# A change to a kernel

A Trainium2 kernel in raw Bass. Each change is traced through the code before it is run; then its result is given, and at the end why.

## The inputs

From the reference program:

~~~python
D_MODEL = 1024
BATCH = 1
SEQ = 512
DEPTH = 1
HEAD_DIM = 64
MIX_WIDTH = D_MODEL
ATTN_WIDTH = MIX_WIDTH // 2
ATTN_Q_HEADS = ATTN_WIDTH // HEAD_DIM
ATTN_KV_HEADS = 2
KV_WIDTH = ATTN_KV_HEADS * HEAD_DIM
WINDOW = 128
ATTN_BLOCK = 128
RWKV_WIDTH = MIX_WIDTH // 4
RWKV_HEADS = RWKV_WIDTH // HEAD_DIM
DECAY_LORA = 64
ICLR_LORA = 64
RWKV_LN_EPS = 64e-5
GLA_VAL_WIDTH = MIX_WIDTH // 4
GLA_HEADS = 4
GLA_VAL_DIM = GLA_VAL_WIDTH // GLA_HEADS
GLA_KEY_WIDTH = GLA_VAL_WIDTH // 2
GLA_KEY_DIM = GLA_KEY_WIDTH // GLA_HEADS
GLA_GATE_LORA = 16
GLA_GATE_NORMALIZER = 16.0
GLA_CHUNK = 64
IN_SPLITS = (ATTN_WIDTH, KV_WIDTH, KV_WIDTH, ATTN_WIDTH,
             3 * RWKV_WIDTH, RWKV_WIDTH,
             GLA_KEY_WIDTH, GLA_KEY_WIDTH, GLA_VAL_WIDTH, GLA_VAL_WIDTH)
IN_WIDTH = 2 * ATTN_WIDTH + 2 * KV_WIDTH + 4 * RWKV_WIDTH + 2 * GLA_KEY_WIDTH + 2 * GLA_VAL_WIDTH
NORM_EPS = 1e-6
DEPTH_2 = 2
N_META = 16
BLOCK_Q = 128
ROPE_THETA = 10000.0
RMS_EPS = 1e-6
def setup_inputs(seed=0):
    out = dict(first_inputs(seed))
    for name, value in second_inputs(seed + 1).items():
        if name != "x":
            out[name + "_2"] = value
    return out
def setup_inputs(seed=0):
    import zlib
    import numpy as np
    out = dict(_drawn_inputs(seed))
    spreads = {}
    factors = {'attn_sinks': 4.357,
     'rwkv_mu_w': 8.0,
     'rwkv_a0': 4.001,
     'rwkv_k_k': 5.165,
     'rwkv_k_a': 2.887,
     'rwkv_ln_w': 3.394,
     'rwkv_ln_b': 4.687,
     'gla_gk_b': 3.448,
     'gla_norm_w': 3.373,
     'da_lambda_q1_2': 8.0,
     'da_subln_2': 3.265,
     'dsa_norm_2': 4.327,
     'dsa_idx_k_norm_2': 5.623,
     'ffn_norm_2': 2.877,
     'ffn_conv_b_2': 2.923}
    for name, (base, spread) in spreads.items():
        noise = np.random.default_rng([zlib.crc32(name.encode()), seed]).standard_normal(out[name].shape)
        drawn = base * np.exp(spread * noise) if base else spread * noise
        out[name] = __import__('jax').numpy.asarray(drawn.astype(out[name].dtype))
    for name, factor in factors.items():
        out[name] = (out[name] * factor).astype(out[name].dtype)
    return out
~~~

## The kernel

This version passes the check below. Parts that the changes do not touch are left out, as marked.

~~~python
import math
from contextlib import ExitStack
import numpy as np
from concourse import mybir
P = 128
D = 1024
KT = D // P
T1 = 512
META = 16
T2 = T1 + META
HALF = T2 // 2
KEEP = META - 4
TK = T2 - KEEP
HALF_K = TK // 2
# ... lines 15 to 21 stand in the diff
COLUMNS = [
# ... lines 23 to 36 left out
N_OUT = 8
N_DA = 24
N_DSA = 31
N_UP = 2 * FT
N_DOWN = 3 * KT
S_IN1 = N_ADA
S_SPLIT = S_IN1 + 1
RING1 = RING // 2
S_OUT1 = S_IN1 + N_IN1
S_DA = S_OUT1 + N_OUT
# ... lines 47 to 49 left out
S_DSA = S_DOWN0 + N_DOWN
S_DSAO = S_DSA + N_DSA
S_UP1 = S_DSAO + N_OUT
S_DOWN1 = S_UP1 + N_UP
N_SLOTS = S_DOWN1 + N_DOWN
def build(nc, ins, out_t):
# ... lines 56 to 62 left out
    def sb(name, shape, dt=F32):
        return ctx.enter_context(nc.sbuf_tensor(name, shape, dt))
    def sem(name):
        return ctx.enter_context(nc.semaphore(name))
# ... lines 67 to 78 left out
    psum = ctx.enter_context(nc.psum_tensor("banks", [P, 8, 512], F32))
# ... lines 80 to 162 left out
    g_cols = cg.take(16)
# ... lines 164 to 195 left out
    r_mt = r_n[:, 0, :, :]
# ... lines 197 to 214 left out
    class Overlay:
        def __init__(self):
            self.at = 0
        def take(self, name, at, dims):
            if at > self.at:
                rounded.enter_context(nc.sbuf_tensor("ahead_of_" + name, [P, at - self.at], F32))
            self.at = at + int(np.prod(dims))
            return rounded.enter_context(nc.sbuf_tensor(name, [P, *dims], F32R))
# ... lines 223 to 226 left out
    ring_r = over.take("ring_r", ARENA + RING1 * KT * P, (RING1, KT * P))
# ... lines 228 to 236 stand in the diff
    hn_hi_flat, hn_lo_flat = (x.rearrange("p k t -> p (k t)") for x in (hn_hi, hn_lo))
    second = ExitStack()
    arena2 = second.enter_context(nc.sbuf_tensor("arena2", [P, ARENA2], F32))
# ... lines 240 to 246 left out
    vch_at = cb.at
# ... lines 248 to 271 left out
    qlast = pt.rearrange("p a b -> p (a b)")[:, 0:8 * 32].rearrange("p (k m) -> p k m", k=8)
# ... lines 273 to 275 left out
    second.close()
    heads_out = ExitStack()
    heads_out.enter_context(nc.sbuf_tensor("ahead_of_o_lo", [P, 2 * T2], F32))
    o_lo = heads_out.enter_context(nc.sbuf_tensor("o_lo", [P, KT, T2], F32R))
# ... lines 280 to 289 stand in the diff
    a_lo = third.enter_context(nc.sbuf_tensor("a_lo", [P, FT, T2], F32R))
    u_in = third.enter_context(nc.sbuf_tensor("u_in", [P, 4, T2 + 2], F32))
    u_c = third.enter_context(nc.sbuf_tensor("u_c", [P, 4, T2], F32))
    third.close()
# ... lines 294 to 298 left out
        return prob_flat[:, j, :]
# ... lines 300 to 317 stand in the diff
    block = ctx.enter_context(nc.Block())
    def bank(b, n=T1):
        return psum[:, b, 0:n]
    def pair(g, parts=P):
        return psum[0:parts, 2 * (g % 3):2 * (g % 3) + 2, 0:HALF]
# ... lines 323 to 359 left out
    def items(v, i):
        return v[:, 8 * i:8 * i + 8]
    def eye64(n):
        return rmask[:, 256:320].rearrange("p (a m) -> p a m", a=1).to_broadcast([P, n, 64])
# ... lines 364 to 382 left out
    G_WI, G_QI, G_Q, G_K, G_V = 2, 3, 7, 15, 23
# ... lines 384 to 408 left out
    def item_bank(hd):
        return 6 + DA_ITEMS.index(hd) % 2
    def unit_cols(hd):
        first = DA_UNITS.index((hd, 0))
# ... lines 413 to 415 left out
    LAST_AT = [v for v, (p, n) in enumerate(DSA_UNITS) if p is None]
    def values_done(v):
        return DA_N + v + 1 + sum(x <= v for x in LAST_AT)
    def outputs_done(v):
        return len(DA_ITEMS) + v + 1 + sum(x <= v for x in LAST_AT)
# ... lines 421 to 437 stand in the diff
    def square_sum(v):
# ... lines 439 to 442 left out
        return prob1(1 + k % 2) if v == 2 else sq[:, k % 2, :]
# ... lines 444 to 450 stand in the diff
        OUTPUT = ((META, T2),)
        def both(g, w, x, j, k, first, last, parts=ALL):
            for a, (lo, hi) in enumerate(parts):
                o = psum[:, 2 * (g % 3) + a, 0:hi - lo]
                mm(o, w[0][:, j, :], x[0][:, k, lo:hi], start=first, stop=False)
                mm(o, w[0][:, j, :], x[1][:, k, lo:hi], start=False, stop=False)
                ins_ = mm(o, w[1][:, j, :], x[0][:, k, lo:hi], start=False, stop=last)
            return ins_
        def norm_sum(v, parts=ALL):
            pe.wait_ge(S["sq_used"], (KT - 1) * (v - 1))
# ... lines 461 to 463 left out
        def project(s0, groups, v, free, after=None, parts=ALL, between=None):
# ... lines 465 to 487 left out
        def dsa_attention():
# ... lines 489 to 514 left out
            def values(v):
                p, n = DSA_UNITS[v]
                if v == 0:
                    pe.wait_ge(S["v_tok"], 16)
                pe.wait_ge(S["a_pt"], DA_N + v + 1)
                if v >= 2:
                    pe.wait_ge(S["a_o"], outputs_done(v - 2))
                if p is None:
                    for j, (_, kj) in enumerate(TILES):
                        for g in range(4):
                            e = (4 * n + g) * P
                            last = mm(psum[32 * g:32 * g + 32, 6 + v % 2, 0:P], pt2[0:kj, v % 2, j // 4, j % 4 * P + 32 * g:j % 4 * P + 32 * g + 32],
                                      vtok[0:kj, j, e:e + P], start=j == 0, stop=j == 4)
                else:
                    for j in range(n + 1):
                        for c in range(2):
                            e = p * P + 64 * c
                            last = mm(psum[64 * c:64 * c + 64, 6 + v % 2, 0:P], vtok[:, j, e:e + 64], pt2[:, v % 2, c, j * P:(j + 1) * P],
                                      start=j == 0, stop=j == n)
                last.then_inc(S["a_pv"], 1)
# ... lines 535 to 549 left out
        def da_attention():
# ... lines 551 to 585 left out
            def values(v):
                hd, n = DA_UNITS[v]
                pe.wait_ge(S["a_pt"], v + 1)
                item = DA_ITEMS.index(hd)
                if n in (0, 4) and item >= 2:
                    pe.wait_ge(S["a_o"], item - 1)
                if hd is None:
                    for j, (_, kj) in enumerate(TILES):
                        for g in range(4):
                            r = slice(32 * g, 32 * g + 32)
                            w = pt[:, v % 2, j * P + 32 * g:j * P + 32 * g + 32] if j < 4 else pt_last[0:16, r]
                            last = mm(psum[r, item_bank(hd), 0:2 * P], w, vtok[0:kj, j, 2 * g * P:2 * (g + 1) * P], start=j == 0, stop=j == 4)
                else:
                    for j in range(n + 1):
                        last = mm(psum[:, item_bank(hd), n * P:(n + 1) * P], pt[:, v % 2, j * P:(j + 1) * P], vtok[:, j, hd * P:(hd + 1) * P],
                                  start=j == 0, stop=j == n)
                last.then_inc(S["a_pv"], 1)
# ... lines 603 to 637 left out
        def residual(s0, base, first_free, parts=ALL, first=0):
# ... lines 639 to 651 left out
        def ffn(i, v, s_up, s_down, base, up_parts=ALL, down_parts=ALL):
# ... lines 653 to 754 left out
        project(S_DSA, range(N_DSA), 4, dsa_free, dsa_after, between=index_scores)
# ... lines 756 to 770 left out
        for a in range(2):
            o = psum[:, 2 * ((KT - 1) % 3) + a, 0:T1 // 2]
            for k in range(FT):
                if a == 0 and k % 8 == 0:
                    w.append(slot(N_SLOTS - 3 + k // 8))
# ... lines 776 to 780 left out
            last.then_inc(S["slot_used"], 1)
# ... lines 782 to 803 stand in the diff
        if n < S_DA:
            act.wait_ge(S["slot_used"], n - SPLIT + 1 if n >= S_SPLIT + SPLIT else S_IN1)
# ... lines 806 to 815 stand in the diff
# ... lines 816 to 818 left out
        A(stat2[:, 6:7], ones[:, 0:1], ACT.Sqrt)
# ... lines 820 to 826 stand in the diff
                A(hn_hi[:, k, t], h[:, k, t], ACT.Identity, scale=gain(k)).then_inc(S["x_hi"], 1)
            if k >= 3:
                act.wait_ge(S["sq_used"], (KT - 1) * (v - 2) + k - 2)
            A(square(v, k)[:, t], h[:, k, t], ACT.Square).then_inc(S["norm_sq"], 1)
        def norm_root(v):
            act.wait_ge(S["norm_var"], v + 1)
            A(rs[:, tokens(v)], rs[:, tokens(v)], ACT.Sqrt).then_inc(S["norm_std"], 1)
        def residual(v, s0, parts, base, gain=None, groups=KT):
            for g in range(groups):
                for part in range(parts):
                    ahead(s0 + parts * g + part)
                act.wait_ge(S["res_done"], base + g + 1)
# ... lines 839 to 850 left out
        def output_high(j, base, func=ACT.Copy, **kw):
# ... lines 852 to 941 left out
        def ffn(i, v, s_up):
# ... lines 943 to 946 left out
            for g in range(N_UP):
# ... lines 948 to 953 left out
                elif g:
# ... lines 955 to 962 left out
# ... lines 963 to 970 stand in the diff
# ... lines 971 to 973 left out
        for g in range(16, N_DA):
            ahead(S_DA + g)
        da_attention()
        residual(3, S_DAO, 1, 0, lambda k: col("ffn_norm", k))
        act.dma_start(cosT, ins["cosT"]).then_inc(S["rope_in"], 16)
        act.dma_start(sinT, ins["sinT"]).then_inc(S["rope_in"], 16)
# ... lines 980 to 985 stand in the diff
        act.wait_ge(S["once_dve"], 4)
        A(k_inv, k_inv, ACT.Sqrt).then_inc(S["once_act"], 1)
        for g in range(2, N_DSA):
            ahead(S_DSA + g)
            for u in range(*IDX_AT.get(g + 1, (0, 0))):
                act.wait_ge(S["i_sc"], u + 1)
                for c in range(2):
                    if u >= 2:
                        act.wait_ge(S["i_acc"], 2 * (u - 2) + c + 1)
                    A(idx_relu(u, c), idx_bank(u, c), ACT.Relu, scale=0.125).then_inc(S["i_relu"], 1)
# ... lines 996 to 1003 left out
        residual(5, S_DSAO, 1, 16, lambda k: col("ffn_norm", 8 + k))
# ... lines 1005 to 1011 stand in the diff
        for a in range(2):
            act.wait_ge(S["res_done"], 24 + KT + a)
            A(square(6, KT - 1)[:, END[a]], h[:, KT - 1, END[a]], ACT.Square).then_inc(S["norm_sq"], 1)
            if a == 0:
                act.wait_ge(S["norm_var"], 7)
                A(rs[:, END[0]], rs[:, END[0]], ACT.Sqrt).then_inc(S["norm_std"], 1)
        act.wait_ge(S["norm_var"], 8)
        A(rs[:, END[1]], rs[:, END[1]], ACT.Sqrt).then_inc(S["norm_std"], 1)
    def weight_low(ve, n):
        ve.wait_ge(S["w_hi_done"], n - S_SPLIT + 1)
# ... lines 1022 to 1033 stand in the diff
                ve.wait_ge(S["x_hi"], KT * v + k + 1)
                V.scalar_tensor_tensor(out=hn_lo[:, k, t], in0=h[:, k, t], scalar=gain(k), in1=hn_hi[:, k, t].bitcast(F32),
                                       op0=ALU.mult, op1=ALU.subtract).then_inc(S["hn_ready"], 1)
            if k:
                ve.wait_ge(S["norm_sq"], KT * v + k + 1)
# ... lines 1039 to 1045 stand in the diff
                V.tensor_scalar(halves(r), psum[:, 6:8, 0:HALF], 1.0 / D, EPS, ALU.mult, ALU.add).then_inc(S["norm_var"], 1)
            elif v == 5:
# ... lines 1048 to 1055 stand in the diff
            st.did(V.tensor_tensor(cosT, cosT, rs[:, :], ALU.mult))
            st.link(V.tensor_tensor(sinT, sinT, rs[:, :], ALU.mult))
        def tables_times(f):
            st.did(V.tensor_scalar(cosT, cosT, f, None, ALU.mult))
# ... lines 1060 to 1068 stand in the diff
            a, b = pair(g), pair(g + 1)
            V.tensor_tensor(halves(rope_t(i, 0)), a, cos2, ALU.mult)
# ... lines 1071 to 1082 stand in the diff
                V.tensor_copy(vtok[0:16, 4, j * P:(j + 1) * P], psum[0:16, 7, 0:P]).then_inc(S["v_tok"], 1)
# ... lines 1084 to 1091 stand in the diff
        def low_half(out, src, hi, gain):
            if gain is None:
                return V.tensor_tensor(out, src, hi.bitcast(F32), ALU.subtract)
            return V.scalar_tensor_tensor(out=out, in0=src, scalar=gain, in1=hi.bitcast(F32), op0=ALU.mult, op1=ALU.subtract)
        def output_low(j, base, gain=None):
            ve.wait_ge(S["o_hi"], base + j + 1)
            low_half(o_lo[:, j, 0:4 * P], turned(j), o_hi[:, j, 0:4 * P], gain).then_inc(S["o_split"], 1)
        def last_low(layer, gain=None):
            ve.wait_ge(S["o_last_hi"], layer + 1)
            low_half(o_lo[:, :, 4 * P:T2], turned_last(), o_hi[:, :, 4 * P:T2], gain).then_inc(S["o_last"], 1)
        def da_attention():
# ... lines 1103 to 1147 left out
            def scale(hd):
# ... lines 1149 to 1187 left out
        def dsa_attention():
            def soft(v):
# ... lines 1190 to 1193 left out
                if p is None:
                    V.tensor_tensor_reduce(out=halves(dsa_prob(v, 0)), in0=psum[:, 2 * (v % 2):2 * (v % 2) + 2, 0:HALF], in1=halves(sel[:, 3, :]),
                                           scale=-0.125, scalar=BIG, op0=ALU.add, op1=ALU.min, accum_out=stat[:, v % 4, 0:1]).then_inc(S["a_max"], 2)
# ... lines 1197 to 1231 left out
            for v in range(N + 2):
# ... lines 1233 to 1238 left out
                if v >= 2:
# ... lines 1240 to 1250 stand in the diff
                elif v == 5:
# ... lines 1252 to 1263 stand in the diff
                ve.wait_ge(S["a_hi_done"], FT * i + m + 1)
                V.tensor_tensor(a_lo[:, m, t], u_c[:, (2 * m + 1) % 4, t], a_hi[:, m, t].bitcast(F32), ALU.subtract).then_inc(S["a_ready"], 1)
            for g in range(N_UP):
                n = N_UP * i + g
                ve.wait_ge(S["slot_used"], s_up + g + 1)
                if i == 0:
# ... lines 1270 to 1279 stand in the diff
                u = u_in[:, g % 4, :]
# ... lines 1281 to 1283 left out
                if g % 2:
                    ve.wait_ge(S["silu_done"], (n + 1) // 2)
                    ve.wait_ge(S["conv_done"], n + 1)
                    V.tensor_tensor(c, u_c[:, (g - 1) % 4, t], c, ALU.mult).then_inc(S["prod_done"], 1)
                elif g:
# ... lines 1289 to 1298 stand in the diff
        for g in range(KT + 2):
# ... lines 1300 to 1306 left out
        ve.wait_ge(S["once_act"], 1)
# ... lines 1308 to 1314 stand in the diff
        for i in range(8):
# ... lines 1316 to 1326 stand in the diff
        V.tensor_scalar(halves(k_other), pair(1), col("idx_norm", 1), col("half_sign"), ALU.mult, ALU.mult).then_inc(S["once_dve"], 1)
        st.link(V.tensor_tensor(k_rs, rs[:, :], rs[:, :], ALU.mult))
        ve.wait_ge(S["once_pe"], 2)
        st.link(V.scalar_tensor_tensor(out=halves(k_inv), in0=psum[:, 6:8, 0:HALF], scalar=1.0 / P, in1=halves(k_rs), op0=ALU.mult, op1=ALU.mult))
        V.tensor_scalar(k_inv, k_inv, EPS, None, ALU.add).then_inc(S["once_dve"], 1)
        scale_tables()
        ve.wait_ge(S["slot_used"], S_DSA + G_WI + 1)
        V.tensor_tensor(halves(wch), pair(G_WI), rs2, ALU.mult).then_inc(S["once_dve"], 1)
        ve.wait_ge(S["once_act"], 3)
        st.link(V.reciprocal(k_inv, k_inv))
# ... lines 1337 to 1344 left out
            last = V.tensor_scalar(wtok[0:w, n - 1, :], psum[0:w, 6, (n - 1) * P:(n - 1) * P + 8], 8.0 ** -0.5, None, ALU.mult)
# ... lines 1346 to 1352 stand in the diff
            x = sel[0:w, n - 1, META:keys(n)]
# ... lines 1354 to 1377 left out
        taken = 0
# ... lines 1379 to 1385 stand in the diff
                        r = slice(64 * c, 64 * c + 64)
                        last = V.tensor_copy(qlast[r, :, 16 * c:16 * c + 16], qs[r, :, 4 * P:T2])
# ... lines 1388 to 1397 left out
        for j in range(8):
            ve.wait_ge(S["slot_used"], S_DSA + G_V + j + 1)
# ... lines 1400 to 1402 left out
            rounds_between(j)
# ... lines 1404 to 1410 stand in the diff
            V.tensor_tensor(h[:, last, END[a]], h[:, last, END[a]], psum[:, 2 * (last % 3) + a, 0:T1 // 2], ALU.add).then_inc(S["res_done"], 1)
        def last_squares(a):
            ve.wait_ge(S["norm_sq"], KT * 7 + a)
            ve.wait_ge(S["sq_used"], last * 4 + last - 1)
            V.tensor_tensor(square_sum(6)[:, END[a]], square_sum(6)[:, END[a]], square(6, last)[:, END[a]], ALU.add).then_inc(S["sq_used"], 1)
        def last_variance(a):
            ve.wait_ge(S["norm_sum"], 7 + a)
            V.tensor_scalar(rs[:, END[a]], psum[:, 6 + a, 0:T1 // 2], 1.0 / D, EPS, ALU.mult, ALU.add).then_inc(S["norm_var"], 1)
        def last_inverse(a):
            ve.wait_ge(S["norm_std"], 7 + a)
            V.reciprocal(rs[:, END[a]], rs[:, END[a]]).then_inc(S["final_done"], 1)
# ... lines 1422 to 1426 left out
                    V.tensor_tensor(h[:, k, END[a]], h[:, k, END[a]], rs[:, END[a]], ALU.mult).then_inc(S["final_done"], 1)
# ... lines 1428 to 1441 left out
    def _(sp):
# ... lines 1443 to 1465 left out
        sp.dma_start(alibi, ins["alibi"]).then_inc(S["tables_in"], 16)
        for n in range(S_IN1 + 6, S_IN1 + 10):
            refill(n)
        sp.dma_start(h[:, :, 0:META], ins["metaT"]).then_inc(S["meta_in"], 16)
        for dst, name in ((bones, "bones"), (causalf[:, :], "causalf"), (rmask[:, :], "rmask"),
                          (lvlmask[:, :, :], "lvlmask"), (glamask[:, :, :], "glamask"), (diagmask[:, :], "diagmask"), (gblock[:, :], "gblock"),
                          (reset64[:, :], "reset64"), (reset128[:, :], "reset128")):
            sp.dma_start(dst, ins[name]).then_inc(S["consts_in"], 16)
        for n in range(S_IN1 + 10, S_DA):
            refill(n)
            j = n - S_IN1 - 20
            if 0 <= j < N_GATE:
# ... lines 1478 to 1484 stand in the diff
                m = 4 * ((i - 8) % 2 if i < 10 else (i - 10) % 4) + r
                dst = (qi_sb if i < 10 else qs if i < 14 else kz)[:, m // 2, :]
# ... lines 1487 to 1500 stand in the diff
        for a in range(2):
            for k in range(0, KT, 4 - 2 * a):
                store(a, k, k + 4 - 2 * a)
        sp.wait_ge(S["out_stored"], 16 * 6)
    @block.tensor
    def _(pe):
# ... lines 1507 to 1510 left out
        def split_slot(n):
            pe.wait_ge(*split_of(n))
# ... lines 1513 to 1548 left out
        def in1(item, g, between=None):
# ... lines 1550 to 1586 left out
        def s1_scores(u):
            n, g = units[u]
            lo = max(0, n - 1) * P
# ... lines 1590 to 1629 left out
        for g in range(12, N_IN1):
            def between(k, at=8 * (g - 12)):
# ... lines 1632 to 1641 left out
        def spread_columns(out, src):
            for n in range(4):
                for s in range(2):
                    last = mm(out[64 * s:64 * s + 64, n * P:(n + 1) * P], src[:, 2 * n + s:2 * n + s + 1].to_broadcast([P, 64]), ident[:, :],
                              start=True, stop=True)
            return last
# ... lines 1648 to 1730 left out
        pe.wait_ge(S["r_inputs"], 6)
# ... lines 1732 to 1739 stand in the diff
        pe.wait_ge(S["g_done"], 2)
# ... lines 1741 to 1802 left out
        for i in range(2):
# ... lines 1804 to 1807 left out
            last.then_inc(S["r_ups"], 1)
            pe.wait_ge(S["r_wtsb"], i + 1)
# ... lines 1810 to 1812 left out
            last.then_inc(S["r_mps"], 1)
        for i in range(2):
            pe.wait_ge(S["r_usb"], i + 1)
# ... lines 1816 to 1818 left out
                last = both_heads(lambda s: r_out(i, 2, c, s), r_tok[:, m, 2, :], r_tok[:, m, 3, :], start=False)
# ... lines 1820 to 1826 stand in the diff
                pe.wait_ge(S["r_ssb"], i + 1 if c == 1 else r_last(i, c - 1))
                both_heads(lambda s: r_out(i, 1 if c % 2 else 3, 0, s), r_mt[:, m, :], r_s[:, m, :]).then_inc(S["r_sps"], 1)
        for i in range(2):
            pe.wait_ge(S["r_ssb"], r_last(i, 6))
# ... lines 1831 to 1833 left out
            last.then_inc(S["r_dps"], 1)
        for i in range(2):
            pe.wait_ge(S["r_dsb"], i + 1)
# ... lines 1837 to 1870 left out
            g.tensor_tensor(g_half(e, lv, 0), edge, b[:, :, 0:1 << lv], ALU.subtract).then_inc(S["g_diff"], 1)
# ... lines 1872 to 1895 left out
    def _(act):
        A = nc.scalar.activation
# ... lines 1898 to 1927 left out
        def ahead(g):
            act.wait_ge(S["slot_used"], S_IN1 + g + 1)
            weight_high(act, S_IN1 + g + SPLIT)
# ... lines 1931 to 2023 left out
        A(r_dec, sg, ACT.Copy, scale=-math.exp(-0.5)).then_inc(S["r_pointwise"], 1)
# ... lines 2025 to 2033 left out
        A(r_cols[:, 0:16], r_cols[:, 0:16], ACT.Sqrt).then_inc(S["r_pointwise"], 1)
        act.wait_ge(S["r_inputs"], 3)
        A(r_e[:, E_DEC], r_dec, ACT.Exp).then_inc(S["r_pointwise"], 1)
        for c in range(4):
            act.wait_ge(S["g_ops"], c + 1)
            A(g_o[:, 0:2, c * P:(c + 1) * P], psum[:, c % 2, 0:2 * P].rearrange("p (j t) -> p j t", j=2), ACT.Copy).then_inc(S["g_ost"], 1)
        act.wait_ge(S["g_ost"], 4)
        for j in range(2):
# ... lines 2042 to 2048 stand in the diff
            A(r_tok[:, m:m + 2, :, :], psum[:, 4 * (k % 2) + 3, :].rearrange("p (u q m) -> p u q m", u=2, q=4), ACT.Copy).then_inc(S["r_toksb"], 1)
        def r_copy(dst, i, b, **kw):
            return A(items(dst, i), r_bank(i, b).rearrange("p (u m) -> p u m", u=8), ACT.Copy, **kw)
        for lv in range(6):
            for i in range(2):
                if lv:
                    act.wait_ge(S["r_tps"], 2 * lv + i + 1)
                    r_copy(r_t, i, 0).then_inc(S["r_tsb"], 1)
                if lv < 4:
                    r_tokens(2 * lv + i)
        for i in range(2):
            act.wait_ge(S["r_wps"], i + 1)
# ... lines 2061 to 2079 left out
        for i in range(2):
            act.wait_ge(S["r_norm_dve"], i + 3)
            A(r_cols[:, 16 + 8 * i:24 + 8 * i], r_cols[:, 16 + 8 * i:24 + 8 * i], ACT.Sqrt).then_inc(S["r_norm_act"], 1)
        act.wait_ge(S["g_done"], 2)
# ... lines 2084 to 2088 left out
        for g in range(N_OUT):
            act.wait_ge(S["slot_used"], S_OUT1 + g + 1)
            if g + SPLIT < N_OUT:
                weight_high(act, S_OUT1 + g + SPLIT)
            if g < N_OUT - 1:
# ... lines 2094 to 2100 stand in the diff
        act_block2(act)
    @block.vector
    def _(ve):
        V = nc.vector
# ... lines 2105 to 2108 left out
        V.tensor_scalar(rs[:, 0:T1], bank(1), 1.0 / D, 1e-6, ALU.mult, ALU.add).then_inc(S["norm_var"], 1)
# ... lines 2110 to 2140 left out
            V.tensor_tensor(h1_lo(k), h1[:, k, 1:T1 + 1], h1_hi(k).bitcast(F32), ALU.subtract).then_inc(S["hn_ready"], 1)
# ... lines 2142 to 2158 left out
        V.scalar_tensor_tensor(out=norm_tmp[:, 0:T1], in0=gz, scalar=-1.0, in1=gz, op0=ALU.mult, op1=ALU.min).then_inc(S["g_absz"], 1)
        weight_low(ve, S_IN1 + 8 + SPLIT)
        ve.wait_ge(S["g_ln"], 1)
        st.link(V.scalar_tensor_tensor(out=gz, in0=gz, scalar=0.0, in1=norm_tmp[:, 0:T1], op0=ALU.min, op1=ALU.subtract))
# ... lines 2163 to 2212 left out
                V.tensor_tensor_scan(g_b, reset128[:, :], gz, 0.0, ALU.mult, ALU.add).then_inc(S["g_cum"], 1)
# ... lines 2214 to 2219 left out
        V.tensor_tensor(g_d[:, 1, :].rearrange("p (n w) -> p n w", w=P), b128[:, :, P - 1:P].to_broadcast([P, 4, P]), b128, ALU.subtract).then_inc(S["g_cum"], 1)
# ... lines 2221 to 2223 left out
            V.tensor_tensor(g_kl[:, lv % 2, :], gk, g_e(lv), ALU.mult).then_inc(S["g_lvl"], 1)
# ... lines 2225 to 2253 left out
        V.tensor_tensor(g_kd, gk, g_d[:, 1, :], ALU.mult).then_inc(S["g_qk"], 1)
        g_level(1)
        ve.wait_ge(S["g_exp"], 5)
        V.tensor_tensor(g_qe, gq, g_d[:, 0, :], ALU.mult).then_inc(S["g_qk"], 1)
# ... lines 2258 to 2306 left out
        def first_level(i):
            ve.wait_ge(S["r_masked"], 4 * i + 4)
            V.tensor_tensor(items(r_n[:, 0], i), items(r_pr, i)[:, :, 0, :], lvlmask[:, 0:1, :].to_broadcast([P, 8, 64]), ALU.mult).then_inc(S["r_n0"], 1)
        for j in range(2):
            ve.wait_ge(S["g_osum"], j + 1)
            V.tensor_scalar(g_cols[:, 8 * j:8 * j + 8], psum[:, 6 + j, 0:8], 1.0 / 64, 1e-5, ALU.mult, ALU.add).then_inc(S["g_ovar"], 1)
# ... lines 2313 to 2324 stand in the diff
        for b in range(4, 8):
            masked(b)
        first_level(1)
        for i in range(2):
            ve.wait_ge(S["r_n0"], i + 1)
            V.tensor_tensor(items(r_x, i)[:, :, 1, :], items(r_n[:, 0], i), eye64(8), ALU.add)
            ve.wait_ge(S["r_tps"], i + 1)
            V.tensor_tensor(items(r_x, i)[:, :, 0, :], r_bank(i, 0).rearrange("p (u m) -> p u m", u=8), eye64(8), ALU.add).then_inc(S["x_upd"], 1)
        for lv in range(1, 5):
            for i in range(2):
                for b in range(2):
                    ve.wait_ge(S["r_xps"], 4 * (lv - 1) + 2 * i + b + 1)
                    ve.wait_ge(S["x_upd"], i + 1 if lv == 1 else 2 + 4 * (lv - 2) + 2 * i + b + 1)
                    x = r_x[:, 8 * i + 4 * b:8 * i + 4 * b + 4]
                    V.tensor_tensor(x, x, r_bank(i, 1 + b).rearrange("p (u a m) -> p u a m", u=4, a=2), ALU.add).then_inc(S["x_upd"], 1)
        for i in range(2):
            ve.wait_ge(S["r_xps"], 16 + i + 1)
            x = items(r_x, i)[:, :, 1, :]
            V.tensor_tensor(x, x, r_bank(i, 1).rearrange("p (u m) -> p u m", u=8), ALU.add).then_inc(S["x_upd"], 1)
        def r_whole(i, b, n=8):
            return r_bank(i, b)[:, 0:64 * n].rearrange("p (u m) -> p u m", u=n)
        for i in range(2):
            ve.wait_ge(S["r_wps"], 2 + 2 * i + 1)
            V.tensor_scalar(items(r_wtt, i), r_whole(i, 0), -1.0, None, ALU.mult).then_inc(S["r_wtsb"], 1)
# ... lines 2349 to 2355 stand in the diff
                            r_el[:, 8 * i:8 * i + 7].rearrange("p (u o) -> p u o", o=1).to_broadcast([P, 7, 64]), ALU.mult).then_inc(S["r_ssb"], 1)
        for c in range(1, 7):
            for i in range(2):
                m = 8 * i + c
                ve.wait_ge(S["r_sps"], 2 * (c - 1) + i + 1)
                V.scalar_tensor_tensor(out=r_s[:, m + 1, :], in0=r_bank(i, 1 if c % 2 else 3)[:, 0:64], scalar=r_el[:, m:m + 1], in1=r_s[:, m + 1, :],
                                       op0=ALU.mult, op1=ALU.add).then_inc(S["r_ssb"], 1)
        for i in range(2):
            ve.wait_ge(S["r_dps"], i + 1)
            V.tensor_tensor(items(r_u, i), r_whole(i, 0), items(r_ub, i), ALU.add).then_inc(S["r_dsb"], 1)
# ... lines 2366 to 2368 left out
            V.tensor_tensor(mix_lo(k), mix[:, k, :], mix_hi(k).bitcast(F32), ALU.subtract).then_inc(S["hn_ready"], 1)
# ... lines 2370 to 2395 left out
            V.tensor_tensor(hn1[:, 0, 0:T1], hn1[:, 0, 0:T1], hn1[:, g, 0:T1], ALU.add).then_inc(S["y_sum"], 1)
# ... lines 2397 to 2429 left out
def _layout(a):
# ... lines 2431 to 2463 left out
    weights = np.concatenate(streams, axis=0)
# ... lines 2465 to 2474 left out
    parts = {
# ... lines 2476 to 2534 left out
def kernel(**inputs):
# ... lines 2536 to 2539 left out
    ins = {k[3:]: nc.dram_tensor(k, v.shape, mybir.dt.from_np(v.dtype), kind="ExternalInput").ap() for k, v in arrays.items()}
# ... lines 2541 to 2545 left out
~~~

## The check

Each version is built for the chip and then run in the instruction-level simulator with its race detector on. The run must end, and the outputs must be finite and agree with the reference within bounds. A version can fail by a data race, a semaphore race, a deadlock, NaN or inf, wrong values, a read of memory that it has not written, or a refusal by the build. The simulator fills memory that was never written with NaN and refuses most reads of bytes that still belong to an earlier tile.

## Change 1, to the kernel above

~~~diff
--- before.py
+++ after.py
@@ -15,7 +15,7 @@
 FFN = 2816
 FT = FFN // P
 RING = 8
-RAW = 4
+W_RING = 4
 SPLIT = 2
 BIG = 1e30
 LAMBDA_INIT = 0.8 - 0.6 * math.exp(0.0)
@@ -228,9 +228,8 @@
     h1_r = over.take("h1_r", ARENA + RING * KT * P, (KT, T1 + 1))
     rounded.close()
     ARENA2 = 29376
-    raw = sb("raw", [P, RAW, KT * P])
-    w_hi = sb("w_hi", [P, SPLIT, KT * P], F32R)
-    w_lo = sb("w_lo", [P, SPLIT, KT * P], F32R)
+    w_hi = sb("w_hi", [P, W_RING, KT * P], F32R)
+    w_lo = sb("w_lo", [P, W_RING, KT * P], F32R)
     hn_hi = sb("hn_hi", [P, KT, T2], F32R)
     hn_lo = sb("hn_lo", [P, KT, T2], F32R)
     sq = sb("sq", [P, 2, T2])
@@ -280,10 +279,6 @@
     heads_out.enter_context(nc.sbuf_tensor("ahead_of_o_hi", [P, ARENA2 - 8 * 2 * T2 - 10 * T2], F32))
     o_hi = heads_out.enter_context(nc.sbuf_tensor("o_hi", [P, KT, T2], F32R))
     heads_out.close()
-    early = ExitStack()
-    early.enter_context(nc.sbuf_tensor("ahead_of_w_third", [P, vch_at], F32))
-    w_third = early.enter_context(nc.sbuf_tensor("w_third", [P, 2, KT * P], F32R))
-    early.close()
     third = ExitStack()
     third.enter_context(nc.sbuf_tensor("tables_again", [P, 2 * T2], F32))
     a_hi = third.enter_context(nc.sbuf_tensor("a_hi", [P, FT, T2], F32R))
@@ -300,18 +295,19 @@
     def dsa_prob(v, c):
         return prob_flat[:, v % 4 * 2 + c, :] if v % 4 < 2 else prob_more[:, (v % 4 - 2) * 2 + c, :]
     w_loaded = [sem(f"w_loaded{r}") for r in range(RING)]
-    raw_loaded = [sem(f"raw_loaded{r}") for r in range(RAW)]
+    hi_loaded = [sem(f"hi_loaded{r}") for r in range(W_RING)]
+    lo_summed = [sem(f"lo_summed{r}") for r in range(W_RING)]
     names = """once_dve once_pe once_act r_sums r_pointwise r_inputs r_norm_pe r_norm_dve r_norm_act slot_used params_in x_in consts_in meta_in out_stored dve_step act_step
         c_in c_silu x_in_2 cond_in ada_copied ada_cols lora_in gate_in gate_used norm_sq norm_sum norm_var norm_std hn_ready shift_diff lora_scaled
         lora_done in1_evac zeroed zero_cols
         s1_scores s1_soft s1_exp s1_prob s1_trans s1_pt s1_pv s1_out v1_trans v1_tok
-        g_absz g_ln g_cum g_diff tables_in g_exp g_lvl g_score g_taken g_zero g_tr g_trc g_qk g_sc g_sd g_ops g_ost g_osq g_osum g_ovar g_ostd g_oinv g_orow g_done
+        g_absz g_ln g_cum g_diff tables_in g_exp g_lvl g_score g_taken g_zero g_tr g_trc g_qk g_sc g_sd g_ops g_ost g_osq g_osum g_ovar g_done
                    r_prod r_masked r_tokps r_toksb
-        r_n0 r_nready r_tps r_tsb r_xps x_upd r_wps r_wsb r_wtsb r_mps r_msb r_ups r_usb r_kps r_sps r_ssb r_dps r_dsb r_yps r_ysb
+        r_n0 r_nready r_tps r_tsb r_xps x_upd r_wps r_wsb r_wtsb r_mps r_ups r_usb r_kps r_sps r_ssb r_dps r_dsb r_yps r_ysb
                 r_done x1_done
             rope_in rope_read rope_done v_ch v_tr v_tok a_sc a_max a_exp a_prob a_tr a_pt a_pv a_o
             hd_sq hd_sum hd_var hd_std hd_tr o_last_tr o_last_hi o_last hd_done res_done u_evac conv_done silu_done a_ready
-            w_hi_done w_split_d w_split_p sq_used x_hi o_hi o_split prod_done a_hi_done final_done y_sum
+            w_hi_done w_split_d w_negated sq_used x_hi o_hi o_split prod_done a_hi_done final_done y_sum
                     i_sc i_relu i_acc sel_done sel_spread q_last""".split()
     scattered = [sem(f"scattered{i}") for i in range(2)]
     S = {n: sem(n) for n in names}
@@ -421,17 +417,13 @@
     HIGH_UNITS = {(None, 1): (0, 4), **{(p, 3): (p, p + 1) for p in range(4, 7)}}
     def hn_base(v):
         return KT * (v + 1)
-    POOL_SLOTS = (S_DA + 2, *range(S_DSA + 3, S_DSAO + 2))
     def split_of(n):
-        if n in POOL_SLOTS:
-            return S["w_split_p"], POOL_SLOTS.index(n) + 1
-        return S["w_split_d"], n - S_SPLIT + 1 - sum(m < n for m in POOL_SLOTS)
+        return S["w_split_d"], n - S_SPLIT + 1
+    def w_turn(n):
+        return (n - S_DA) % W_RING, 16 * ((n - S_DA) // W_RING + 1)
     def split_at(n):
-        if n == S_DA + 2:
-            return w_third[:, 0, :], w_third[:, 1, :]
-        if n == N_SLOTS - 1:
-            return hn_hi_flat[:, 0:KT * P], hn_lo_flat[:, 0:KT * P]
-        return w_hi[:, (n - S_DA) % SPLIT, :], w_lo[:, (n - S_DA) % SPLIT, :]
+        r = w_turn(n)[0]
+        return w_hi[:, r, :], w_lo[:, r, :]
     END = (slice(META, META + T1 // 2), slice(META + T1 // 2, T2))
     def tokens(v):
         return slice((0, KEEP, META)[max(0, v - 4)], T2)
@@ -444,7 +436,8 @@
     def tensor_block2(pe):
         mm = nc.tensor.matmul
         def slot(n):
-            pe.wait_ge(*split_of(n))
+            r, count = w_turn(n)
+            pe.wait_ge(lo_summed[r], count)
             return [w.rearrange("p (k m) -> p k m", k=KT) for w in split_at(n)]
         ALL = ((0, HALF), (HALF, T2))
         KEPT = ((KEEP, KEEP + HALF_K), (KEEP + HALF_K, T2))
@@ -782,22 +775,36 @@
         last_sum(1)
     def pool_block2(pool):
         g = nc.gpsimd
-        def weight_rest(n):
-            pool.wait_ge(S["w_hi_done"], n - S_SPLIT + 1)
-            hi, lo = split_at(n)
-            g.tensor_tensor(lo, raw[:, (n - S_DA) % RAW, :], hi.bitcast(F32), ALU.subtract).then_inc(S["w_split_p"], 1)
+        def high_load(n):
+            if n >= N_SLOTS:
+                return
+            if n >= S_DA + W_RING:
+                pool.wait_ge(S["slot_used"], n - W_RING + 1)
+            g.dma_start(split_at(n)[0], ins["weights"][n]).then_inc(hi_loaded[w_turn(n)[0]], 16)
+        def low_sum(n):
+            if n >= N_SLOTS:
+                return
+            pool.wait_ge(S["w_negated"], n - S_DA + 1)
+            g.dma_start(split_at(n)[1], ins["weights"][n], accum_op=ALU.add).then_inc(lo_summed[w_turn(n)[0]], 16)
         def output_rests(base):
             for k in range(KT):
                 pool.wait_ge(S["o_hi"], base + k + 1)
                 g.tensor_tensor(o_lo[:, k, :], oT[:, k, :], o_hi[:, k, :].bitcast(F32), ALU.subtract).then_inc(S["o_split"], 1)
-        weight_rest(POOL_SLOTS[0])
+        pool.wait_ge(S["hn_ready"], 3 * KT)
+        for n in range(S_DA, S_DA + W_RING):
+            high_load(n)
+        for n in range(S_DA, S_DA + W_RING - 1):
+            low_sum(n)
         pool.wait_ge(S["norm_var"], 3)
         g.memset(da_qlast, 0.0).then_inc(S["zeroed"], 1)
-        pool.wait_ge(S["norm_var"], 5)
-        g.memset(qlast, 0.0).then_inc(S["zeroed"], 1)
-        for n in POOL_SLOTS[1:]:
-            weight_rest(n)
-        output_rests(8)
+        for n in range(S_DA, N_SLOTS):
+            if n == S_DSA + 6:
+                pool.wait_ge(S["norm_var"], 5)
+                g.memset(qlast, 0.0).then_inc(S["zeroed"], 1)
+            if n == S_DSAO:
+                output_rests(8)
+            low_sum(n + W_RING - 1)
+            high_load(n + W_RING)
     def weight_high(act, n):
         if n >= N_SLOTS:
             return
@@ -806,10 +813,11 @@
             act.wait_ge(*ring_loaded(n))
             nc.scalar.activation(ring_hi(n), ring_slot(n), ACT.Copy).then_inc(S["w_hi_done"], 1)
             return
-        act.wait_ge(S["slot_used"], S_DA if n == S_DA + 2 else S_DOWN1 if n == N_SLOTS - 1 else max(S_DA, n - SPLIT + 1))
-        j = n - S_DA
-        act.wait_ge(raw_loaded[j % RAW], 16 * (j // RAW + 1))
-        nc.scalar.activation(split_at(n)[0], raw[:, j % RAW, :], ACT.Copy).then_inc(S["w_hi_done"], 1)
+        r, count = w_turn(n)
+        act.wait_ge(hi_loaded[r], count)
+        if n < S_DA + W_RING:
+            act.wait_ge(S["slot_used"], S_DA)
+        nc.scalar.activation(split_at(n)[1], split_at(n)[0].bitcast(F32), ACT.Copy, scale=-1.0).then_inc(S["w_negated"], 1)
     def act_block2(act):
         A = nc.scalar.activation
         st = Steps(act, S["act_step"])
@@ -820,7 +828,7 @@
         act.dma_start(cosT, ins["cosT"]).then_inc(S["rope_in"], 16)
         act.dma_start(sinT, ins["sinT"]).then_inc(S["rope_in"], 16)
         def ahead(n):
-            weight_high(act, n + SPLIT)
+            weight_high(act, n + W_RING - 1)
         def norm_tile(v, k, gain):
             t = tokens(v)
             if v < 6:
@@ -963,8 +971,7 @@
         def to_k(m):
             return kz[:, m // 2, :]
         for i in range(8):
-            if i:
-                ahead(S_DA + 2 * i)
+            ahead(S_DA + 2 * i)
             if i:
                 scatter(i - 1, (i - 1) % 4, to_plain_q if i <= 4 else to_k)
             ahead(S_DA + 2 * i + 1)
@@ -980,6 +987,7 @@
         ffn(0, 3, S_UP0)
         residual(4, S_DOWN0, 3, 8, lambda k: col("dsa_norm", k))
         ahead(S_DSA)
+        act.wait_ge(S["slot_used"], S_DSA + 1)
         A(halves(prob1(0)), pair(0), ACT.Square).then_inc(S["once_act"], 1)
         norm_root(4)
         ahead(S_DSA + 1)
@@ -1005,7 +1013,6 @@
         ffn(1, 5, S_UP1)
         A(stat2[:, 6:7], ones[:, 0:1], ACT.Sqrt)
         residual(6, S_DOWN1, 3, 24, groups=KT - 1)
-        weight_high(act, N_SLOTS - 1)
         for k in range(KT - 1):
             A(h[:, k, META:T2], h[:, k, META:T2], ACT.Identity, scale=col("final_norm", k)).then_inc(S["x_hi"], 1)
         act.wait_ge(S["sq_used"], (KT - 1) * 4 + KT - 3)
@@ -1022,12 +1029,6 @@
         nc.vector.tensor_tensor(ring_lo(n), ring_slot(n), ring_hi(n).bitcast(F32), ALU.subtract).then_inc(S["w_split_d"], 1)
     def vector_block2(ve, st):
         V = nc.vector
-        def weight_low(n):
-            if n >= N_SLOTS:
-                return
-            ve.wait_ge(S["w_hi_done"], n - S_SPLIT + 1)
-            hi, lo = split_at(n)
-            V.tensor_tensor(lo, raw[:, (n - S_DA) % RAW, :], hi.bitcast(F32), ALU.subtract).then_inc(S["w_split_d"], 1)
         def norm_tile(v, k, gain):
             t = tokens(v)
             if v < 6:
@@ -1039,7 +1040,7 @@
                 if k > 1:
                     ve.wait_ge(S["sq_used"], (KT - 1) * (v - 2) + k - 1)
                 V.tensor_tensor(square_sum(v)[:, t], square_sum(v)[:, t], square(v, k)[:, t], ALU.add).then_inc(S["sq_used"], 1)
-        def norm_scale(v, between=None):
+        def norm_scale(v):
             ve.wait_ge(S["norm_sum"], v + 1)
             r = rs[:, tokens(v)]
             if v < 5:
@@ -1048,8 +1049,6 @@
                 V.tensor_scalar(halves(r), psum[:, 6:8, 0:HALF_K], 1.0 / D, EPS, ALU.mult, ALU.add).then_inc(S["norm_var"], 1)
             else:
                 V.tensor_scalar(r, psum[:, 6, 0:T1], 1.0 / D, EPS, ALU.mult, ALU.add).then_inc(S["norm_var"], 1)
-            if between is not None:
-                weight_low(between)
             ve.wait_ge(S["norm_std"], v + 1)
             st.link(V.reciprocal(r, r))
         def scale_tables():
@@ -1060,9 +1059,7 @@
             st.link(V.tensor_scalar(sinT, sinT, f, None, ALU.mult))
         rs2 = halves(rs[:, :])
         cos2, sin2 = halves(cosT), halves(sinT)
-        def rope(i, s0, g, lows=True):
-            if lows and g:
-                weight_low(s0 + g + 2)
+        def rope(i, s0, g):
             ve.wait_ge(S["slot_used"], s0 + g + 2)
             if i >= 2:
                 ve.wait_ge(scattered[i % 2], 128 * (i // 2))
@@ -1071,12 +1068,10 @@
             V.tensor_tensor(halves(rope_t(i, 1)), b, sin2, ALU.mult)
             V.tensor_tensor(halves(rope_t(i, 2)), a, sin2, ALU.mult)
             V.tensor_tensor(halves(rope_t(i, 3)), b, cos2, ALU.mult).then_inc(S["rope_read"], 1)
-            if lows and g:
-                weight_low(s0 + g + 3)
             ve.wait_ge(S["rope_read"], i + 1)
             V.tensor_tensor(rope_t(i, 0), rope_t(i, 0), rope_t(i, 1), ALU.subtract)
             V.tensor_tensor(rope_t(i, 3), rope_t(i, 3), rope_t(i, 2), ALU.add).then_inc(S["rope_done"], 1)
-        def values(s0, g0, base, lows):
+        def values(s0, g0, base):
             def to_tokens(j):
                 ve.wait_ge(S["v_tr"], base + j + 1)
                 V.tensor_copy(vtok[:, 0:4, j * P:(j + 1) * P], psum[:, 6, :].rearrange("p (n m) -> p n m", n=4))
@@ -1084,8 +1079,6 @@
             for j in range(8):
                 ve.wait_ge(S["slot_used"], s0 + g0 + j + 1)
                 V.tensor_tensor(halves(vch[:, j % 2, :]), pair(g0 + j), rs2, ALU.mult).then_inc(S["v_ch"], 1)
-                if lows:
-                    weight_low(s0 + g0 + j + 2)
                 if j:
                     to_tokens(j - 1)
             to_tokens(7)
@@ -1240,11 +1233,7 @@
                     out(v - 2)
         def residual(v, s0, parts, base, gain=None, groups=KT):
             for g in range(groups):
-                for part in range(parts):
-                    n = s0 + parts * g + part
-                    if part < parts - 1:
-                        weight_low(n + 2)
-                ve.wait_ge(S["slot_used"], n + 1)
+                ve.wait_ge(S["slot_used"], s0 + parts * (g + 1))
                 x = h[:, g, tokens(v)]
                 if v < 5:
                     V.tensor_tensor(halves(x), halves(x), pair(g), ALU.add).then_inc(S["res_done"], 1)
@@ -1252,12 +1241,11 @@
                     V.tensor_tensor(halves(x), halves(x), kept_pair(g), ALU.add).then_inc(S["res_done"], 1)
                 else:
                     V.tensor_tensor(x, x, kept_bank(g), ALU.add).then_inc(S["res_done"], 1)
-                weight_low(n + 2)
                 norm_tile(v, g, gain)
         def ffn(i, v, s_up, s_down, base, gain=None):
             if i == 0:
                 st.link(V.memset(u_in[:, :, 0:2], 0.0))
-            norm_scale(v, s_up + 2)
+            norm_scale(v)
             t = tokens(v + 1)
             taps = [slice(t.start + j, T2 + j) for j in range(3)]
             def product_rest(m):
@@ -1270,10 +1258,6 @@
                     V.tensor_tensor(halves(u_in[:, g % 4, 2:T2 + 2]), pair(g), rs2, ALU.mult).then_inc(S["u_evac"], 1)
                 else:
                     V.tensor_tensor(halves(u_in[:, g % 4, KEEP + 2:T2 + 2]), kept_pair(g), halves(rs[:, KEEP:T2]), ALU.mult).then_inc(S["u_evac"], 1)
-                if g == 0:
-                    weight_low(s_up + 3)
-                elif g > 1:
-                    weight_low(s_up + g + 2)
                 ve.wait_ge(S["u_evac"], n + 1)
                 w = [col("conv_w", 3 * N_UP * i + N_UP * j + g) for j in range(3)]
                 c = u_c[:, g % 4, t]
@@ -1289,10 +1273,8 @@
                     product_rest(g // 2 - 1)
             product_rest(FT - 1)
             residual(v + 1, s_down, 3, base, gain, KT - i)
-        weight_low(S_DA)
         ve.wait_ge(S["norm_sum"], 2)
         V.tensor_scalar(rs[:, 0:T1], bank(1), 1.0 / D, 1e-6, ALU.mult, ALU.add).then_inc(S["norm_var"], 1)
-        weight_low(S_DA + 1)
         ve.wait_ge(S["norm_std"], 2)
         st.link(V.reciprocal(rs[:, 0:T1], rs[:, 0:T1]))
         scaled = st.n
@@ -1308,7 +1290,7 @@
         st.link(V.tensor_tensor(stat2[:, 4:5], stat2[:, 3:4], stat2[:, 2:3], ALU.subtract))
         st.did(V.tensor_scalar(stat2[:, 4:5], stat2[:, 4:5], -LAMBDA_INIT, None, ALU.add))
         st.link(V.tensor_scalar(stat2[:, 5:6], col("subln"), 1.0 - LAMBDA_INIT, None, ALU.mult))
-        norm_scale(2, S_DA + 3)
+        norm_scale(2)
         ve.wait_ge(S["rope_in"], 32)
         st.did(V.scalar_tensor_tensor(out=cosT, in0=cosT, scalar=-0.125, in1=rs[:, :], op0=ALU.mult, op1=ALU.mult))
         st.link(V.scalar_tensor_tensor(out=sinT, in0=sinT, scalar=-0.125, in1=rs[:, :], op0=ALU.mult, op1=ALU.mult))
@@ -1316,11 +1298,11 @@
             if i == 4:
                 tables_times(-8.0)
             rope(i, S_DA, 2 * i)
-        values(S_DA, 16, 0, True)
+        values(S_DA, 16, 0)
         da_attention()
         residual(3, S_DAO, 1, 0, lambda k: col("ffn_norm", k))
         ffn(0, 3, S_UP0, S_DOWN0, 8, lambda k: col("dsa_norm", k))
-        norm_scale(4, S_DSA + 2)
+        norm_scale(4)
         ve.wait_ge(S["rope_in"], 64)
         ve.wait_ge(S["slot_used"], S_DSA + 2)
         V.tensor_scalar(halves(k_own), pair(0), col("idx_norm", 0), None, ALU.mult)
@@ -1346,7 +1328,7 @@
         last.then_inc(S["once_dve"], 1)
         ve.wait_ge(S["once_dve"], 7)
         for i in range(2):
-            rope(8 + i, S_DSA, G_QI + 2 * i, lows=False)
+            rope(8 + i, S_DSA, G_QI + 2 * i)
         def index_sums(u):
             n, p = IDX_UNITS[u]
             w = TILES[n][1]
@@ -1379,7 +1361,7 @@
         for g in range(9, G_V + 1):
             if g % 2:
                 i = 10 + (g - 9) // 2
-                rope(i, S_DSA, g - 2, lows=False)
+                rope(i, S_DSA, g - 2)
                 if i == 16:
                     ve.wait_ge(S["zeroed"], 3)
                     for c in range(2):
@@ -1404,7 +1386,6 @@
         dsa_attention()
         residual(5, S_DSAO, 1, 16, lambda k: col("ffn_norm", 8 + k))
         ffn(1, 5, S_UP1, S_DOWN1, 24)
-        weight_low(N_SLOTS - 1)
         last = KT - 1
         def last_residual(a):
             ve.wait_ge(S["slot_used"], N_SLOTS - 2 + a)
@@ -1478,7 +1459,6 @@
                 if j:
                     sp.wait_ge(S["gate_used"], j)
                 sp.dma_start(gate_w, ins["gate_w"][j]).then_inc(S["gate_in"], 16)
-        SCATTER_AFTER = {S_DSA + 10 + 2 * (i - 8): i for i in range(8, 18)}
         def dsa_scatter(i):
             sp.wait_ge(S["rope_done"], i + 1)
             for r in range(4):
@@ -1487,14 +1467,8 @@
                 for half, src in enumerate((rope_t(i, 0), rope_t(i, 3))):
                     at = 64 * (m % 2) + 32 * half
                     sp.dma_start(dst[at:at + 32], src[32 * r:32 * r + 32, :]).then_inc(scattered[i % 2], 16)
-        sp.wait_ge(S["hn_ready"], 3 * KT)
-        for r in range(RAW):
-            sp.dma_start(raw[:, r, :], ins["weights"][S_DA + r]).then_inc(raw_loaded[r], 16)
-        for j in range(RAW, N_SLOTS - S_DA):
-            sp.wait_ge(*split_of(S_DA + j - RAW))
-            sp.dma_start(raw[:, j % RAW, :], ins["weights"][S_DA + j]).then_inc(raw_loaded[j % RAW], 16)
-            if S_DA + j in SCATTER_AFTER:
-                dsa_scatter(SCATTER_AFTER[S_DA + j])
+        for i in range(8, 18):
+            dsa_scatter(i)
         def store(a, k, end):
             sp.wait_ge(S["final_done"], (KT + 1) * a + 1 + end)
             sp.dma_start(out_t[:, k:end, END[a].start - META:END[a].stop - META], h[:, k:end, END[a]]).then_inc(S["out_stored"], 16)
@@ -1732,8 +1706,8 @@
         for m in range(8):
             products(m)
         for j in range(2):
-            pe.wait_ge(S["g_oinv"], j + 1)
-            spread_columns(bank(6 + j), g_cols[:, 8 * j:8 * j + 8]).then_inc(S["g_orow"], 1)
+            pe.wait_ge(S["g_ovar"], 2 + j + 1)
+            spread_columns(bank(6 + j), g_cols[:, 8 * j:8 * j + 8]).then_inc(S["g_osum"], 1)
         pe.wait_ge(S["r_inputs"], 7)
         for m in range(8, 12):
             products(m)
@@ -1820,7 +1794,7 @@
             last.then_inc(S["r_kps"], 1)
         for i in range(2):
             pe.wait_ge(S["r_wsb"], 3 + i)
-            pe.wait_ge(S["r_msb"], i + 1)
+            pe.wait_ge(S["r_wtsb"], 2 + i + 1)
         for c in range(1, 7):
             for i in range(2):
                 m = 8 * i + c
@@ -2042,7 +2016,7 @@
             A(g_o_sq(j), g_o[:, j, :], ACT.Square).then_inc(S["g_osq"], 1)
         for j in range(2):
             act.wait_ge(S["g_ovar"], j + 1)
-            A(g_cols[:, 8 * j:8 * j + 8], g_cols[:, 8 * j:8 * j + 8], ACT.Sqrt).then_inc(S["g_ostd"], 1)
+            A(g_cols[:, 8 * j:8 * j + 8], g_cols[:, 8 * j:8 * j + 8], ACT.Sqrt).then_inc(S["g_osq"], 1)
         def r_tokens(k):
             act.wait_ge(S["r_tokps"], k + 1)
             m = 2 * TURNS[k]
@@ -2094,7 +2068,7 @@
                 A(y1(g), bank(OUT_BANKS[g]), ACT.Copy)
             A(hn1[:, g, 0:T1], bank(OUT_BANKS[g]), ACT.Square).then_inc(S["norm_sq"], 1)
         A(y1(N_OUT - 1), bank(OUT_BANKS[N_OUT - 1]), ACT.Copy)
-        for n in range(S_DA, S_DA + SPLIT + 1):
+        for n in range(S_DA, S_DA + W_RING - 1):
             weight_high(act, n)
         act.wait_ge(S["norm_var"], 2)
         A(rs[:, 0:T1], rs[:, 0:T1], ACT.Sqrt).then_inc(S["norm_std"], 1)
@@ -2313,12 +2287,12 @@
         masked(0)
         masked(1)
         for j in range(2):
-            ve.wait_ge(S["g_ostd"], j + 1)
-            V.reciprocal(g_cols[:, 8 * j:8 * j + 8], g_cols[:, 8 * j:8 * j + 8]).then_inc(S["g_oinv"], 1)
+            ve.wait_ge(S["g_osq"], 2 + j + 1)
+            V.reciprocal(g_cols[:, 8 * j:8 * j + 8], g_cols[:, 8 * j:8 * j + 8]).then_inc(S["g_ovar"], 1)
         masked(2)
         masked(3)
         for j in range(2):
-            ve.wait_ge(S["g_orow"], j + 1)
+            ve.wait_ge(S["g_osum"], 2 + j + 1)
             st.link(V.scalar_tensor_tensor(out=g_kl[:, j, :], in0=bank(6 + j), scalar=col("gla_norm"), in1=g_o[:, j, :], op0=ALU.mult, op1=ALU.mult))
             V.tensor_tensor(mix[:, 6 + j, :], g_kl[:, j, :], ggate[:, j, :], ALU.mult).then_inc(S["g_done"], 1)
         first_level(0)
@@ -2349,7 +2323,7 @@
         st.link(V.memset(r_s.rearrange("p (i c) m -> p i c m", i=2)[:, :, 0, :], 0.0))
         for i in range(2):
             ve.wait_ge(S["r_mps"], i + 1)
-            V.tensor_tensor(items(r_mt, i), r_whole(i, 0), eye64(8), ALU.add).then_inc(S["r_msb"], 1)
+            V.tensor_tensor(items(r_mt, i), r_whole(i, 0), eye64(8), ALU.add).then_inc(S["r_wtsb"], 1)
         for i in range(2):
             ve.wait_ge(S["r_kps"], i + 1)
             V.tensor_tensor(r_s[:, 8 * i + 1:8 * i + 8], r_whole(i, 2, 7),
~~~

### Trace

Step 1. The hunks.
- `RAW = 4` becomes `W_RING = 4`. `raw` goes; `w_hi` and `w_lo` grow from 2 to 4 slots. `w_third` goes.
- `raw_loaded` goes; `hi_loaded` and `lo_summed` (4 each) come. `g_ostd`, `g_oinv`, `g_orow`, `r_msb` fold into `g_osq`, `g_ovar`, `g_osum`, `r_wtsb`; `w_split_p` is replaced by `w_negated`.
- `split_of` and `split_at` are rewritten and `w_turn` comes; `slot` waits on `lo_summed`.
- Pool issues both weight DMAs, the second one accumulating; ACT writes `-hi` into `w_lo`.
- ACT's `ahead` reaches 3 slots on instead of 2. A `slot_used` wait is added before the Square of `pair(0)`, and the special last slot goes.
- Block 2's DVE `weight_low` calls go. SP's block 2 weight loop keeps only the scatters.

Step 2. Space and semaphores. Per partition, `raw` was 4·4096 = 16384 B and `w_hi`, `w_lo` 8192 B each: 32768 B. Now there are two of 16384 B: 32768 B, no growth. Semaphores: minus 4 (`raw_loaded`), plus 8, minus 4 folded names, and one name for one: net 0.

Step 3. Which bytes does the first load hit? `rounded.close()` precedes these tensors, so they lie over early storage. The new `w_hi` covers exactly the bytes of old `raw`, and its first write has the same guard, `pool.wait_ge(S["hn_ready"], 3 * KT)`. The new `w_lo` covers old `w_hi` plus `w_lo`; ACT waits `slot_used` at `S_DA` before writing it for `n < S_DA + W_RING`, as old ACT did for the bytes of old `w_hi`. Pool's clock differs from SP's, but `hn_ready` = 24 is the end of the `mix_lo` writes on DVE, downstream of block 1's data. The printed lines show no straggler.

Step 4. Is the arithmetic right? `g.dma_start(split_at(n)[0], ins["weights"][n])` goes from float32 to float32r. The Trainium skill's DMA page says that a float32r destination always casts and that casting and accumulating belong to GpSimd's queue; both DMAs are issued there. So hi is the rounded weight, ACT writes `-hi` exactly with `scale=-1.0`, and the accumulate gives `w - hi`: the former low half. Whether cast and accumulate may be combined on one DMA the Trainium skill does not say; each belongs to this queue. No destination element is named twice.

Step 5. The same page warns that nothing holds an accumulate's bytes between read and write. Slot `S_DA`: hi DMA, `hi_loaded[0]` = 16, ACT negates, `w_negated` = 1, Pool waits 1, accumulates, `lo_summed[0]` = 16, PE waits 16. Slot `S_DA+4`: `high_load` waits `slot_used` ≥ `S_DA+1`, so PE has finished slot `S_DA`; count 32 on both semaphores. ACT rewrites `w_lo[0]` only after `hi_loaded[0]` ≥ 32, issued after that wait, so PE's reads of old lo are ordered too. At most one DMA is in flight per semaphore, so no count is filled by two. The last slot, index 206 of 207, has turn 206 % 4 = 2, count 16·52 = 832.

Step 6. Does Pool's order deadlock? Iteration n does `low_sum(n+3)` then `high_load(n+4)`. The first needs ACT's `ahead(n)`, which needs the hi of n+3, issued at iteration n−1 after `slot_used` ≥ n. PE already has slots up to n+2. First trip: three slots are negated before block 2, and `ahead(S_DA)`, now unconditional, makes `S_DA+3`. In the query loop at i = 4, `ahead(S_DA+8)` needs only slots before 8 used, and `scatter(3)` follows it. The rotary step for i waits on the scatter of i−2, so no cycle arises.

Step 7. Pool's inserts. The `norm_var` ≥ 3 wait comes after three sums that ACT feeds before block 2; `norm_var` 3 needs no slot beyond them. At `S_DSA+6`, `norm_var` ≥ 5 has been met before projection gets that far. `zeroed` ≥ 3 is needed at i = 16, g = 21, later. At `S_DSAO`, `output_rests(8)` waits for `o_hi` up to 16. By then low halves to `S_DSAO+2` are summed and hi `S_DSAO+3` is loaded; ACT's last pre-attention `ahead(S_DSA+30)` needs only `S_DSAO+2`. Attention can finish, then `residual(5)` supplies `S_DSAO+3`. No cycle.

Step 8. Is each slot negated once? Calls cover `S_DA`+0..23, then 8, 44 (part of `ffn` is left out), 24, 31, 8, 44, and 21 in `residual(6)` with `groups=KT - 1`. The last is `ahead(S_DOWN1+20)`, giving `S_DOWN1+23` = `N_SLOTS-1`. That matches the removal of the separate call, and PE's last three slots occupy distinct ring places.

Step 9. What did the old `ahead(n)` order by the way? It waited `slot_used` ≥ n+1; now ACT learns only ≥ n. ACT's `pair(0)` Square depended on the former, and it now has `act.wait_ge(S["slot_used"], S_DSA + 1)`. Other printed ACT reads have their own: `i_sc` for the Relus, `res_done` for residuals, `norm_var` for roots. Lines 996 to 1003 and most of `ffn` are left out.

Step 10. Removed DVE `weight_low` calls also removed waits and gaps. Each neighbour keeps its wait: `slot_used` before PSUM reads, `rope_read` before the rotary combination, `u_evac` before the convolution, `norm_std` before the reciprocal. `residual` waits `s0 + parts * (g + 1)`, equal to the old `n + 1`.

Step 11. Merged semaphores. `g_ovar`: DVE adds 2 variances, then 2 reciprocals; ACT waits 1, 2 and PE 3, 4. `g_osq`: ACT squares, then roots; DVE waits 3, 4. `g_osum`: PE sums, then spreads; DVE waits 3, 4. `r_wtsb`: DVE adds 2, then 2; PE waits 1, 2, later 3, 4. Each has one incrementing engine, in order, so no count can be met by another increment.

Step 12. SP's scatters lost their pacing by weights. `sp.wait_ge(S["rope_done"], i + 1)` stays, and rotary step 8 follows `slot_used` ≥ `S_DSA+5`, hence after the first FFN's reads of the overlaid storage. The loop of 10 scatters is the old set in order.

Step 13. Nothing found breaks. The riskiest access is the accumulating DMA into `w_lo`, closed by `pool.wait_ge(S["w_negated"], n - S_DA + 1)` before it and `pe.wait_ge(lo_summed[r], count)` after it. Remaining doubt lies in the builder's view of a float32r accumulate and in ACT lines left out. The forecast is a pass.

Verdict before the run: it passes the check (chance of passing: 75 in 100).

### Result

The version passed the check. It also gave the right result on a Trainium2 chip.

## Why change 1 passed

A near version failed with a data race:

~~~text
PsumBankConflict: PSUM bank conflict (core 0): Activation READ(banks) and the earlier PE WRITE(banks) both use PSUM bank 0, partitions 0-31, and nothing orders them: the earlier instruction is PE instruction #7472 and engine Activation is only synchronized with PE instructions through #7427.
Prior Instruction I-8480 :  PE Matmult out=[dt.float32@banks_set:[[4096, 128], [1, 264]]] in=[dt.float32r@hn_hi_set+3696:[[4224, 128], [1, 264]], dt.float32r@w_lo_set+896:[[4096, 128], [1, 128]]] start_tensor_calc=False stop_tensor_calc=True tile_size=(128, 128) tile_position=(0, 0) 
[cut]
~~~

From that version to this one:

~~~diff
--- before.py
+++ after.py
@@ -988,4 +988,5 @@
         residual(4, S_DOWN0, 3, 8, lambda k: col("dsa_norm", k))
         ahead(S_DSA)
+        act.wait_ge(S["slot_used"], S_DSA + 1)
         A(halves(prob1(0)), pair(0), ACT.Square).then_inc(S["once_act"], 1)
         norm_root(4)
~~~

The easiest place to break was ACT's read of PSUM in `A(halves(prob1(0)), pair(0), ACT.Square)`. `pair(0)` is banks 0 and 1, filled by the matmuls of slot `S_DSA`.

Formerly `ahead(S_DSA)` called `weight_high(act, n + SPLIT)`, whose wait `n - SPLIT + 1` came to `slot_used` ≥ `S_DSA + 1`, so it ordered the Square by the way. Now `ahead` handles slot `S_DSA + 3`. ACT waits on `hi_loaded`, and Pool issued that load after `n - W_RING + 1`, that is `slot_used` ≥ `S_DSA`, one slot short.

The near version lacks only `act.wait_ge(S["slot_used"], S_DSA + 1)`. Its message names a PE write to bank 0 and an Activation read, ordered only through PE #7427 while the write is #7472. The printed matmult is the last into bank 0 for that slot: `hn_hi_set+3696` is k = 7, 7 · 528, with stop set. The message does not print the reading instruction; it is this Square: the one added line before it removes the fault, `norm_root(4)` after it reads only `rs`, and the next call, `ahead(S_DSA + 1)`, already brings `slot_used` ≥ `S_DSA + 1` through Pool's load of slot `S_DSA + 4`.

The rule comes from the PSUM skill page and the message: two engines on one bank and quadrant must be ordered. In the passing code the added line orders the Square after every matmul of the slot.

The trace in hindsight. The forecast was right. Step 9 decided it: it saw that ACT now learns only `slot_used` ≥ n instead of n+1, and closed the Square with the added wait, which is what the near version shows.

Step 13 ranked the accumulating DMA as riskiest; no near run tested that. Step 4's doubt, a cast and an accumulate on one DMA, is settled by the pass and the chip run. Step 7's "has been met before projection" and step 6's freedom from cycles rested partly on left-out `project` lines, and step 9 left lines 996 to 1003 and most of `ffn` open; the pass shows that no deadlock or race came of them, but not that `norm_var` reached 5 before the projection began.

To carry over. When a change makes a helper wait for an earlier count or on another semaphore, list each following PSUM read on that engine that relied on the old wait, and recount which slot the new wait proves finished.
